# A change to a kernel

A Trainium2 kernel in Tile. Each change is traced through the code before it is run; then its result is given, and at the end why.

## The inputs

From the reference program:

~~~python
D_MODEL = 1024
BATCH = 1
SEQ = 512
DEPTH = 1
GRID_W = 64
CTX_LEN = 256
N_ADA = 6
DIFF_HEADS = 8
DIFF_DH = 64
Q_W = 2 * DIFF_HEADS * DIFF_DH
K_W = 2 * DIFF_HEADS * DIFF_DH
V_W = DIFF_HEADS * 2 * DIFF_DH
ATTN_OUT = V_W
Q_BLK = 128
ROPE_BASE = 10000.0
SGU_CHUNK = 128
SGU_GROUPS = 8
SGU_W = 1024
SGU_GROUP_W = SGU_W // SGU_GROUPS
Z_W = 2 * SGU_W
GATE_W = 2 * D_MODEL
IN_W = Q_W + K_W + V_W + Z_W + GATE_W
PEER_HEADS = 8
PEER_N_KEYS = 128
PEER_N_EXPERTS = PEER_N_KEYS * PEER_N_KEYS
PEER_TOPK = 16
PEER_PK_DIM = 128
PEER_Q_DIM = 2 * PEER_PK_DIM
PEER_BLK = 128
RMS_EPS = 1e-6
DEPTH_2 = 2
N_MIXERS = 2
RWKV_HEAD = 64
RWKV_HEADS = D_MODEL // RWKV_HEAD
DECAY_LORA = 64
AAA_LORA = 64
MV_LORA = 32
GATE_LORA = 160
GN_EPS = 64e-5
N_RWKV_BRANCHES = 6
ATT_HEADS = 16
QK_HEAD = 64
V_HEAD = 64
Q_LORA = 256
KV_LORA = 128
IDX_HEADS = 8
IDX_DIM = 64
TOPK_MAX = 256
Q_BLOCK = 128
DSA_IN = Q_LORA + KV_LORA + IDX_DIM + IDX_HEADS
REL_BUCKETS = 32
REL_MAX_DIST = 128
def setup_inputs(seed=0):
    out = dict(first_inputs(seed))
    for name, value in second_inputs(seed + 1).items():
        if name != "x":
            out[name + "_2"] = value
    return out
def setup_inputs(seed=0):
    import zlib
    import numpy as np
    out = dict(_drawn_inputs(seed))
    spreads = {}
    factors = {'g_pre_mix': 4.968,
     'g_post_mix': 6.045,
     'g_post_ffn': 8.0,
     'b_gate': 8.0,
     'lambda_q1': 4.087,
     'lambda_q2': 8.0,
     'lambda_k2': 3.921,
     'subln_g': 7.364,
     'sgu_ln_g': 7.849,
     'sgu_ln_b': 7.892,
     'sgu_b': 7.763,
     'rwkv_w1_2': 5.348,
     'rwkv_w2_2': 5.242,
     'rwkv_a0_2': 5.475,
     'rwkv_k_k_2': 8.0,
     'rwkv_k_a_2': 5.014,
     'rwkv_lnx_g_2': 8.0,
     'rwkv_lnx_b_2': 8.0,
     'dsa_q_norm_g_2': 8.0,
     'dsa_kv_norm_g_2': 8.0,
     'dsa_kidx_g_2': 8.0,
     'dsa_kidx_b_2': 8.0,
     'ffn_conv_b_2': 5.959}
    for name, (base, spread) in spreads.items():
        noise = np.random.default_rng([zlib.crc32(name.encode()), seed]).standard_normal(out[name].shape)
        drawn = base * np.exp(spread * noise) if base else spread * noise
        out[name] = __import__('jax').numpy.asarray(drawn.astype(out[name].dtype))
    for name, factor in factors.items():
        out[name] = (out[name] * factor).astype(out[name].dtype)
    return out
~~~

## The kernel

This version passes the check below. Parts that the changes do not touch are left out, as marked.

~~~python
import math
from contextlib import ExitStack
import numpy as np
import concourse.bass as bass
import concourse.tile as tile
from concourse import mybir
F32 = mybir.dt.float32
F32R = mybir.dt.float32r
BF16 = mybir.dt.bfloat16
U32 = mybir.dt.uint32
AF = mybir.ActivationFunctionType
OP = mybir.AluOpType
AX = mybir.AxisListType
PSUM = bass.MemoryType.PSUM
DRAM = bass.MemoryType.DRAM
D = 1024
S = 512
NCTX = 256
NTOK = S + NCTX
# ... lines 20 to 33 left out
def rope_perm():
    idx = []
    for g in range(4):
        for half in range(2):
            for h in range(4):
                base = (4 * g + h) * 64
                for f in range(32):
                    axis, j = divmod(f, 16)
                    idx.append(base + axis * 32 + half * 16 + j)
# ... lines 43 to 52 left out
def pack_cols(I):
    parts, off = [], 0
    def put(name, a):
# ... lines 56 to 58 left out
        parts.append(a)
# ... lines 60 to 79 left out
    I = {k: np.asarray(v) for k, v in I.items()}
# ... lines 81 to 161 left out
class WStream:
    def __init__(self, B, raw_bufs=3, bufs=4):
# ... lines 164 to 173 left out
        self.split = {}
# ... lines 175 to 190 left out
    def _split(self, more=True):
# ... lines 192 to 194 left out
        t, n = self.raws.pop(self.ns)
        h = self.hp.tile([128, 2048], F32R, name="wh", tag="wh")
        l = self.lp.tile([128, 2048], F32R, name="wl", tag="wl")
        self.B.split(t[:, :n], h[:, :n], l[:, :n], self.hi_eng, self.lo_eng)
        self.split[self.ns] = (h, l)
# ... lines 200 to 202 left out
    def pieces(self, n=4):
        self.prime()
        t, w = self.raws.pop(self.ns)
# ... lines 206 to 208 left out
        for i in range(n + 1):
            if i < n:
                e = slice(i * w // n, (i + 1) * w // n)
                self.B.split(t[:, e], h[:, e], None, self.hi_eng)
            if pe:
                self.B.split(t[:, pe], h[:, pe], l[:, pe], None, self.lo_eng)
# ... lines 215 to 217 left out
        self.split[self.ns] = (h, l)
# ... lines 219 to 223 left out
    def get(self):
# ... lines 225 to 228 left out
        return self.split.pop(i)
class Builder:
# ... lines 231 to 234 left out
    def pool(self, name, bufs=1, space=None, side=None):
# ... lines 236 to 241 left out
    def split(self, src, hi, lo, he="act", le="dve"):
        nc = self.nc
        if he == "act":
            nc.scalar.copy(hi, src)
        elif he == "dve":
            nc.vector.tensor_copy(hi, src)
        elif he == "pool":
            nc.gpsimd.tensor_scalar(hi, src, 1.0, 0.0, op0=OP.mult, op1=OP.add)
        if lo is None:
            return
        (nc.vector if le == "dve" else nc.gpsimd).tensor_tensor(lo, src, hi.bitcast(F32), op=OP.subtract)
    def mm3(self, ps, w, x, first, last):
        mm = self.nc.tensor.matmul
        mm(ps, w[0], x[0], start=first, stop=False)
        mm(ps, w[0], x[1], start=False, stop=False)
        mm(ps, w[1], x[0], start=False, stop=last)
    def gemm_t(self, slab, m, xh, xl, n0, n1, ps, between=None):
        h = slab[0].rearrange("p (k c) -> p k c", k=KT)
        l = slab[1].rearrange("p (k c) -> p k c", k=KT)
        c = slice(m * 128, m * 128 + 128)
        for k in range(KT):
            self.mm3(ps, (h[:, k, c], l[:, k, c]), (xh[:, k, n0:n1], xl[:, k, n0:n1]), k == 0, k == KT - 1)
            if between and k % 2:
                between()
    def gemm_n(self, slabs, xh, xl, t0, ps):
        kk = 0
        n = 4 * len(slabs)
        for s in slabs:
            h = s[0].rearrange("p (k c) -> p k c", k=4)
            l = s[1].rearrange("p (k c) -> p k c", k=4)
            for k in range(4):
                self.mm3(ps, (xh[:, kk, t0:t0 + 128], xl[:, kk, t0:t0 + 128]), (h[:, k], l[:, k]), kk == 0, kk == n - 1)
                kk += 1
    def acc_pool(self, c, bufs=4):
# ... lines 276 to 448 left out
    def residual(self, t, half, alpha, ps):
        for _ in self.residual_steps(t, half, alpha, ps):
            pass
    def residual_steps(self, t, half, alpha, ps):
        V, S_ = self.nc.vector, self.nc.scalar
        x, m = self.x[t], self.lnm[:, t]
        e = [slice(0, 512), slice(512, 1024)]
# ... lines 456 to 468 left out
    def flip(self, t, pool, tag="acc", x=None):
        ts_ = slice(t * 128, (t + 1) * 128)
        for q in range(2):
            k4 = slice(4 * q, 4 * q + 4)
# ... lines 473 to 475 left out
            self.split(p, self.xth[:, k4, ts_], self.xtl[:, k4, ts_])
    def last_gemm(self, a, slabs, nk, pool, tag, alpha, out=None):
        kt = nk // 2
        w = lambda half, k: [s[:, (k % kt) * 512:(k % kt) * 512 + 512] for s in slabs[2 * half + k // kt]]
        def gemm(t, half, ps=None, ks=None):
            ps = pool.tile([128, 512], F32, name=tag, tag=tag) if ps is None else ps
            for k in range(nk) if ks is None else ks:
                self.mm3(ps, a(k, t), w(half, k), k == 0, k == nk - 1)
            return ps
        first = [(0, 0), (0, 1), (1, 0)]
        ps = [gemm(*o, None, range(nk - 1)) for o in first] + [None]
        for (t, half), p in zip(first + [(1, 1)], ps):
# ... lines 488 to 492 left out
        for t, half in order:
# ... lines 494 to 500 left out
    def phase_in(self, cx):
# ... lines 502 to 508 left out
        with ExitStack() as c:
# ... lines 510 to 514 left out
            def load(n):
                w = wp.tile([128, 2048], F32, name="wada", tag="wada")
                nc.sync.dma_start(out=w, in_=A["ada_a"][n])
                ada.append(w.rearrange("p (k c) -> p k c", k=4))
# ... lines 519 to 531 left out
            def norm(i0, i1, name):
                for i in range(i0, i1):
                    S_.activation(junk, xt[i], AF.Square, accum_out=ss[:, i:i + 1])
                rs = self.rstd(sp, ss[:, i0:i1], 1.0 / D, RMS_EPS, name)
                for i in range(i0, i1):
                    V.tensor_scalar(xt[i], xt[i], rs[:, i - i0:i - i0 + 1], None, op0=OP.mult)
            norm(0, 4, "rs")
            for n in range(4):
# ... lines 540 to 547 left out
                if n == 1:
                    norm(4, 6, "rsc")
                if n > 0:
                    for k in range(4 * n - 4, min(4 * n, 8)):
# ... lines 552 to 554 left out
                        (V.tensor_copy if k % 2 else S_.copy)(xT[:, k], px)
# ... lines 556 to 567 left out
            for k in range(KT):
                h = xT[:, k]
                V.tensor_scalar(h, h, gs[:, k, 0:1], mc[:, k, 0:1], op0=OP.mult, op1=OP.add)
                self.split(h, self.hT_h[:, k], self.hT_l[:, k], "act", "pool" if k % 2 else "dve")
        def context():
            for k in range(KT):
# ... lines 574 to 579 left out
                self.split(h, hc[:, 0], hc[:, 1], "act", "pool")
# ... lines 581 to 583 left out
    def ada_rest(self, ctx):
# ... lines 585 to 598 left out
        for i in range(32):
            if i < 30:
                ws.append(load(i + 2))
            nc.vector.scalar_tensor_tensor(junk, ws.pop(0), 1.0, crow, op0=OP.mult, op1=OP.mult, accum_out=mt[:, i:i + 1])
# ... lines 603 to 614 left out
        for half in range(2):
# ... lines 616 to 621 left out
    def phase_proj(self, ctx):
# ... lines 623 to 627 left out
        self.d_k = self.dram.tile([16, 2, 64, NTOK], F32, name="d_k")
        self.d_v = self.dram.tile([2, 128, 6, 1024], F32, name="d_v")
        with ExitStack() as c:
            tp = c.enter_context(self.pool(name="sg_t", bufs=2))
            pp = c.enter_context(self.pool(name="sg_p", bufs=2, space=PSUM))
            with ExitStack() as cz:
# ... lines 634 to 663 left out
                def mix(j, u):
# ... lines 665 to 671 left out
                    self.split(mx, sgh[:, j], sgl[:, j], "act", "pool")
                us = []
                for j in range(10):
                    if j < 8:
# ... lines 676 to 681 left out
                        us.append(u)
                    if j > 1:
                        mix(j - 2, us.pop(0))
# ... lines 685 to 714 left out
            for _ in bg:
                pass
        with ExitStack() as c:
# ... lines 718 to 726 left out
            for which in range(2):
                for g in range(4):
# ... lines 729 to 734 left out
                    for m in range(2):
                        p = self.acc.tile([128, 512], F32, name="acc", tag="acc")
                        self.gemm_t(slab, m, hh, hl, 0, S, p)
                        ps.append(p)
                        if which:
                            pc = pp.tile([128, 512], F32, name="pc", tag="pc")
                            self.gemm_t(slab, m, hch, hcl, 0, NCTX, pc[:, 0:NCTX])
                            nc.scalar.copy(outs[m][:, 0:NCTX], pc[:, 0:NCTX])
# ... lines 743 to 749 left out
                    for m in range(2):
                        h = tp.tile([128, nt], F32R, name="qh", tag="qh")
                        l = tp.tile([128, nt], F32R, name="ql", tag="ql")
                        self.split(outs[m], h, l)
                        for s, a in ((0, h), (1, l)):
                            self.raw(nc.sync, dst[4 * g:4 * g + 4, s, 32 * m:32 * m + 32, :], a)
            for half in range(2):
                slabs = [ws.get(), ws.get()]
                cs = slice(half * 512, (half + 1) * 512)
                for t in range(6):
# ... lines 760 to 766 left out
                    self.split(ps, vh, vl)
# ... lines 768 to 787 left out
    def phase_attn(self, ctx):
# ... lines 789 to 793 left out
        with ExitStack() as c:
# ... lines 795 to 797 left out
            ap_ = c.enter_context(self.pool(name="at_a", bufs=1))
            sp = c.enter_context(self.pool(name="at_s", bufs=3))
            pp = c.enter_context(self.pool(name="at_p", bufs=2, space=PSUM))
            mp = c.enter_context(self.pool(name="at_m", bufs=2, space=PSUM))
            kp = c.enter_context(self.pool(name="at_k", bufs=3))
            ones = ap_.tile([128, 128], F32, name="ones")
            nc.gpsimd.memset(ones, 1.0)
            def load_v(h):
                v = vp.tile([128, 2, 6, 128], F32R, name="av", tag="av")
                for s in range(2):
                    self.raw(nc.sync, v[:, s], self.d_v[s, :, :, h * 128:(h + 1) * 128])
                return v
            def load_qk(j):
                q = qp.tile([128, 512], F32R, name="aq", tag="aq")
                k = kp.tile([128, 2, NTOK], F32R, name="ak", tag="ak")
                self.raw(nc.sync, q, self.d_q[j].rearrange("s d t -> (s d) t"))
                for s in range(2):
                    for r in range(2):
                        self.raw(nc.sync, k[64 * r:64 * r + 64, s], self.d_k[j, s])
                return q, k
            def scores(q, k, n):
                ps = pp.tile([128, NTOK], F32, name="sc", tag="sc", bufs=3)
                w = q[:, n % 4 * 128:n % 4 * 128 + 128]
                for a, b in ((0, 512), (512, NTOK)):
                    for s in range(2):
                        nc.tensor.matmul(ps[:, a:b], w, k[:, s, a:b], start=(s == 0), stop=(s == 1))
                return ps
            def largest(ps, st, j):
# ... lines 826 to 832 stand in the diff
                nc.vector.reciprocal(st[:, 6:8], st[:, 4:6])
                nc.vector.tensor_tensor(st[:, 7:8], st[:, 7:8], self.nlam, op=OP.mult)
                nc.gpsimd.tensor_scalar(p1, p1, st[:, 7:8], 0.0, op0=OP.mult, op1=OP.add)
            def combine(p0, p1, st, n):
                if n % 2:
                    nc.scalar.activation(p0, p0, AF.Copy, scale=st[:, 6:7])
                    nc.gpsimd.tensor_tensor(p0, p0, p1, op=OP.add)
                else:
                    nc.vector.scalar_tensor_tensor(p0, p0, st[:, 6:7], p1, op0=OP.mult, op1=OP.add)
            def turned(a):
                pts = []
                for r in range(2):
                    pt = mp.tile([128, 3, 128], F32, name="pt", tag="m")
                    for k in range(3):
                        kk = 3 * r + k
# ... lines 848 to 869 stand in the diff
            nc.scalar.preload_act_table_set("natural_log_exp_and_others")
# ... lines 871 to 882 stand in the diff
                        qk[2 * h + 2] = load_qk(2 * h + 2)
                        vs[h + 1] = load_v(h + 1)
                    for j in range(2):
                        ps[n, j] = scores(*qk[2 * h + j], n)
# ... lines 887 to 898 stand in the diff
                    largest(ps[n, 0], st[n], 0)
                    p[n, 0] = powers(ps.pop((n, 0)), st[n], 0)
                if 0 <= n - 1 < 32:
                    weights(p[n - 1, 1], st[n - 1])
# ... lines 903 to 914 stand in the diff
        nc, tc, A, ws = self.nc, self.tc, self.A, self.ws
        self.d_xn = self.dram.tile([4, 128, 1024], F32, name="d_xn")
        with ExitStack() as c:
            sp = c.enter_context(self.pool(name="mg_s", bufs=1))
            tp = c.enter_context(self.pool(name="mg_t", bufs=2))
            yh = sp.tile([128, 8, 512], F32R, name="yh")
            yl = sp.tile([128, 8, 512], F32R, name="yl")
            self.late = ExitStack()
            self.post_pools(self.late)
            for i in range(4):
                slab = ws.get()
                for m in range(2):
                    j = 2 * i + m
                    ga = tp.tile([128, 512], F32, name="mga", tag="mga")
                    ys = tp.tile([128, 512], F32, name="mys", tag="mys")
                    nc.scalar.dma_start(out=ga, in_=self.d_ga[j])
                    nc.scalar.dma_start(out=ys, in_=self.d_ys[j])
                    ps = self.acc.tile([128, 512], F32, name="acc", tag="acc")
                    self.gemm_t(slab, m, self.oh, self.ol, 0, S, ps)
                    nc.vector.tensor_tensor(ga, ps, ga, op=OP.mult)
                    nc.vector.tensor_tensor(ga, ga, ys, op=OP.add)
                    self.split(ga, yh[:, j], yl[:, j], "act", "pool" if j < 6 else "dve")
            self.h2h = self.big.tile([128, 8, 512], F32R, name="h2h", tag="bh")
# ... lines 938 to 951 left out
        tp = cl.enter_context(self.pool(name="mg_u", bufs=2, side="right"))
# ... lines 953 to 959 left out
    def post(self, t, half, ps):
        nc = self.nc
        sp, tp, gg, xr, y, ss = self.po
        e = slice(half * 512, (half + 1) * 512)
        x, y = xr[t], y[t]
        junk = tp.tile([128, 512], BF16, name="mjk", tag="mjk")
        nc.scalar.activation(junk, ps, AF.Square, accum_out=ss[:, t, half:half + 1])
# ... lines 967 to 974 left out
        nc.scalar.activation(y, x, AF.Square, accum_out=ss[:, t, 2:3])
        rs = self.rstd(tp, ss[:, t, 2:3], 1.0 / D, RMS_EPS, "mrs2")
        nc.scalar.activation(y, x, AF.Copy, scale=rs)
    def turn(self, t):
        nc = self.nc
        sp, tp, gg, xr, y, ss = self.po
        ts_ = slice(t * 128, (t + 1) * 128)
        for q in range(2):
            k4 = slice(4 * q, 4 * q + 4)
# ... lines 984 to 990 left out
            self.split(h, self.h2h[:, k4, ts_], self.h2l[:, k4, ts_], "act", "pool" if q else "dve")
    def to_t(self, tiles, scale, bias, hi, lo, tp):
        nc = self.nc
        for k in range(KT):
# ... lines 995 to 997 left out
            if scale is None:
                self.split(px, hi[:, k], lo[:, k])
            else:
                h = tp.tile([128, 512], F32, name="mga", tag="mga")
                nc.vector.tensor_scalar(h, px, scale[:, k:k + 1], bias[:, k:k + 1], op0=OP.mult, op1=OP.add)
                self.split(h, hi[:, k], lo[:, k], "act", "pool" if k % 2 else "dve")
    def phase_peer(self):
# ... lines 1005 to 1009 left out
        with ExitStack() as c:
# ... lines 1011 to 1018 left out
            with ExitStack() as cq:
# ... lines 1020 to 1029 left out
                def turned(t, qd, q):
# ... lines 1031 to 1034 left out
                    nc.scalar.copy(qT, pt)
                    return t, qd, qT
                def score(t, qd, qT):
# ... lines 1038 to 1041 left out
                    nc.scalar.copy(sc, ps)
# ... lines 1043 to 1045 left out
                for n in range(18):
                    qd, t = divmod(n, 4)
                    if n < 16:
# ... lines 1049 to 1057 left out
                        nc.scalar.copy(q, ps)
                        jk = tp.tile([128, 128], BF16, name="jk", tag="jk")
                        for b in range(4):
                            nc.scalar.activation(jk, q[:, b * 128:(b + 1) * 128], AF.Square, accum_out=ss[:, t, 4 * qd + b:4 * qd + b + 1])
                    if q2:
                        score(*q2.pop())
                    if q1:
                        q2.append(turned(*q1.pop()))
                    if n < 16:
                        q1.append((t, qd, q))
# ... lines 1068 to 1086 left out
            for _ in work:
# ... lines 1088 to 1092 left out
        with ExitStack() as c:
            pv = c.enter_context(self.pool(name="ex_p", bufs=4, space=PSUM))
            ap_ = c.enter_context(self.pool(name="ex_a", bufs=12))
# ... lines 1096 to 1100 left out
            def load(u):
                if u < 128:
# ... lines 1103 to 1108 left out
                    loaded.append((gt, h))
            def prep(i, acts):
                slab = ws.get() if i not in EARLY else None
                for m in range(2):
                    load(2 * i + m + AHEAD)
                    gt, h = loaded.pop(0)
# ... lines 1115 to 1120 left out
                    ah = ap_.tile([128, 512], F32R, name="ah", tag="ah")
                    al = ap_.tile([128, 512], F32R, name="al", tag="al")
                    self.split(h, ah, al, "act", "pool")
                    acts.append((ah, al))
# ... lines 1125 to 1130 left out
            for g in range(16):
# ... lines 1132 to 1135 left out
                if g == 15:
# ... lines 1137 to 1141 left out
                    def load_xn(t):
                        xn.append(fp.tile([128, 1024], F32, name="pxn", tag="pxn", bufs=2))
# ... lines 1144 to 1147 left out
                for dh in range(2):
# ... lines 1149 to 1151 left out
                    for t in range(4):
# ... lines 1153 to 1156 left out
                        for k in range(8):
# ... lines 1158 to 1162 left out
                            self.mm3(ps, a, w, k == 0, k == 7)
                        yt = y[t][:, dh * 512:(dh + 1) * 512]
                        if g == 0:
                            nc.scalar.copy(yt, ps)
# ... lines 1167 to 1170 left out
                        if last and t < 3:
                            for _ in post[t]:
# ... lines 1173 to 1176 left out
    def peer_post(self, t, sp, gg, xn):
# ... lines 1178 to 1180 left out
        e = slice(0, 512), slice(512, 1024)
        ss = sp.tile([128, 4], F32, name=f"yss{t}")
        for half in range(2):
            jk = sp.tile([128, 512], BF16, name="yjk", tag="yjk")
            S_.activation(jk, y[:, e[half]], AF.Square, accum_out=ss[:, half:half + 1])
# ... lines 1186 to 1196 left out
        for half, src in ((0, y[:, e[0]]), (1, y2)):
# ... lines 1198 to 1202 left out
    def shift_turn(self, t):
# ... lines 1204 to 1206 left out
        for q in range(2):
            k4 = slice(4 * q, 4 * q + 4)
# ... lines 1209 to 1211 left out
            nc.scalar.copy(xT[:, k4, a:b], px)
# ... lines 1213 to 1216 left out
    def route(self, ctx, val, idx, ss, iota, pp):
# ... lines 1218 to 1226 left out
        def choose(t):
# ... lines 1228 to 1264 left out
            for a in range(2):
                for h in range(0, 8, 2):
# ... lines 1267 to 1270 left out
                    pend.append((a, h, eq))
                    if len(pend) > 2:
                        reduce(*pend.pop(0))
# ... lines 1274 to 1286 left out
        def place():
            q, oa, ob = queue.pop(0)
# ... lines 1289 to 1294 left out
            nc.scalar.copy(gs[:, :, q % 8 * 4:q % 8 * 4 + 4].rearrange("p i t -> p t i"), pg)
            if q % 8 == 7:
                nc.sync.dma_start(out=self.d_g[q // 8], in_=blocks.pop(q // 8))
        def spread(q):
# ... lines 1299 to 1305 left out
            queue.append((q, oa, ob))
# ... lines 1307 to 1357 left out
    def rwkv_prep(self, c, rwc, pc, bon, chain):
# ... lines 1359 to 1371 left out
        def mixing(i, tmp, out, e=slice(0, 512)):
            fs = []
            for k in range(KT + 1):
                if k < KT:
                    if len(out) == k:
                        out.append([xp.tile([128, 512], F32R, name=n, tag=n) for n in ("xmh", "xml")])
                    f = tmp(k)
                    fs.append(f)
                    if i is not None:
                        V.scalar_tensor_tensor(f[:, e], xx[:, k, e], mixall[:, i, k:k + 1], xT[:, k, e], op0=OP.mult, op1=OP.add)
                    S_.copy(out[k][0][:, e], f[:, e])
# ... lines 1383 to 1386 left out
        def mixed(i, tmp):
            out = []
            for _ in mixing(i, tmp, out):
                pass
            return out
        def gt(slab, m, x, ps, first=True, last=True, beside=None):
            h = slab[0].rearrange("p (k c) -> p k c", k=KT)
            l = slab[1].rearrange("p (k c) -> p k c", k=KT)
            cs = slice(m * 128, m * 128 + 128)
            for k in range(KT):
                self.mm3(ps, (h[:, k, cs], l[:, k, cs]), x[k], first and k == 0, last and k == KT - 1)
                if beside is not None:
                    next(beside, None)
            if beside is not None:
                for _ in beside:
# ... lines 1402 to 1408 left out
        with ExitStack() as c2:
# ... lines 1410 to 1416 left out
            e0_, e1_ = slice(0, 384), slice(384, 512)
# ... lines 1418 to 1420 left out
            for _ in self.tail:
# ... lines 1422 to 1425 left out
            for k in range(KT):
                self.mm3(first[:, e0_], [a[:, k] for a in w0], [a[:, e0_] for a in x[k]], k == 0, k == KT - 1)
# ... lines 1428 to 1430 left out
            for _ in mixing(0, xa, x, e1_):
                pass
            for k in range(KT):
                self.mm3(first[:, e1_], [a[:, k] for a in w0], [a[:, e1_] for a in x[k]], k == 0, k == KT - 1)
# ... lines 1435 to 1442 left out
            def ranks():
                todo = [(i, k) for k in range(KT) for i in (3, 4)] + [(5, k) for k in range(KT)]
                ready = []
                for n, (i, k) in enumerate(todo + [(None, None)] * 2):
                    if i is not None:
# ... lines 1448 to 1451 left out
                        S_.copy(h, f)
                    if ready and n <= len(todo):
                        (V if n % 3 == 0 else G).tensor_tensor(ready[-1][3], ready[-1][4], ready[-1][2].bitcast(F32), op=OP.subtract)
                    if len(ready) == 2 or i is None:
                        i_, k_, *x = ready.pop(0)
                        w = low_w if i_ < 5 else gate_w
                        w = [a.rearrange("p (k c) -> p k c", k=KT)[:, k_] for a in w]
                        for m in ((0, 1) if i_ == 5 else (i_ - 3,)):
                            self.mm3(low_p[m + 1 if i_ == 5 else 0], [a[:, m * 128:m * 128 + 128] for a in w], x[:2],
                                     k_ == 0 and i_ != 4, k_ == KT - 1 and i_ != 3)
                        if (i_, k_) == (4, KT - 1):
                            u = lt.tile([128, 512], F32, name="lo", tag="lo")
                            S_.activation(u[0:64], low_p[0][0:64], AF.Tanh)
                            S_.copy(u[64:128], low_p[0][64:128])
                            self.split(u, uh, ul, le="pool")
                        if (i_, k_) == (5, KT - 1):
                            for m in range(2):
# ... lines 1469 to 1471 left out
                                self.split(u, h.bitcast(F32R), l.bitcast(F32R), le="pool")
                                for o, d in ((h, self.d_gh), (l, self.d_gl)):
                                    nc.sync.dma_start(out=d.bitcast(F32)[:, m], in_=o)
                    if i is not None:
                        ready.append((i, k, h, l, f))
# ... lines 1477 to 1480 left out
            for _ in range(2):
                next(low_steps)
            split = None
            for j in range(8):
# ... lines 1485 to 1495 left out
                for k in range(KT if j else 0):
                    if j == 7:
                        next(make, None)
                    self.mm3(ps, (h[:, k], l[:, k]), x[k], k == 0, k == KT - 1)
                    if j < 4 and PLAN[j][k] == "1":
                        next(low_steps, None)
                    if WPLAN[j] and WPLAN[j][k] == "1":
                        split = split or ws.pieces()
                        if next(split):
                            split = None
                if j == 2:
                    gate_w = ws.get()
                if j == 3:
                    for _ in low_steps:
                        pass
                o = lt.tile([128, 512], F32, name="lo", tag="lo")
                S_.copy(o, ps)
                nc.sync.dma_start(out=self.d_r[j], in_=o)
            for _ in make:
# ... lines 1515 to 1518 left out
        def value(half, t):
            ps = acc()
            for k in range(KT):
                sl = slabs[k // 4]
                w = [a.rearrange("p (k c) -> p k c", k=4)[:, k % 4] for a in sl]
                self.mm3(ps, [a[:, t * 128:(t + 1) * 128] for a in x[k]], w, k == 0, k == KT - 1)
                if k == KT - 1:
                    o = vp.tile([128, 512], F32, name="vo", tag="vo")
                    S_.copy(o, ps)
                    (nc.sync if half and t else S_).dma_start(out=self.d_rv[t, :, half * 512:(half + 1) * 512], in_=o)
                yield
        halves = ((0, slice(0, 64)), (1, slice(64, 128)))
        c8 = lambda a: a.rearrange("p (c t) -> p c t", c=8)
        with ExitStack() as c2:
# ... lines 1533 to 1542 left out
            sq, kk, f = (xT[:, i] for i in range(3))
# ... lines 1544 to 1546 left out
            def low(j, o, bias):
                ps = acc()
                cs = slice(j * 128, j * 128 + 128)
                self.mm3(ps, (slab2[0][:, cs], slab2[1][:, cs]), (uh, ul), True, True)
# ... lines 1551 to 1575 left out
            def spill(j):
                r, P, bk = st.pop(j)
# ... lines 1578 to 1582 left out
                for hp, rs in halves:
# ... lines 1584 to 1586 left out
                    S_.copy(bkn[:, :, hp], pt)
# ... lines 1588 to 1592 left out
                S_.copy(bon[:, :, 2 * j:2 * j + 2], pb[:, 0:8].rearrange("p (t h) -> p t h", h=2))
# ... lines 1594 to 1601 left out
            def spread():
                for _ in range(2):
                    next(beside, None)
            for j in range(9):
                if j < 8:
# ... lines 1607 to 1612 left out
                    S_.activation(sq, psk, AF.Square, scale=kcol)
# ... lines 1614 to 1620 left out
                if j == 8:
                    for _ in beside:
# ... lines 1623 to 1628 left out
                    for _ in range(6):
# ... lines 1630 to 1633 left out
                if j < 8:
                    pn = acc()
                    for t in range(4):
                        nc.tensor.matmul(pn[:, 2 * t:2 * t + 2], sq[:, t * 128:t * 128 + 128], bo[:, 0:128:64], start=True, stop=True)
# ... lines 1638 to 1641 left out
                    S_.copy(sq.rearrange("p (a d) -> p a d", d=64), rn.unsqueeze(2).to_broadcast([128, 8, 64]))
                for _ in sc_:
# ... lines 1644 to 1649 left out
                if j < 8:
                    pn = acc()
                    for t in range(4):
                        nc.tensor.matmul(pn[:, t * 128:t * 128 + 128], sq[:, t * 128:t * 128 + 128], self.ident, start=True, stop=True)
                if j > 0:
                    next(sp_, None)
                if j < 8:
# ... lines 1657 to 1662 left out
                    S_.copy(bk[:, :, 2], bk[:, :, 0])
# ... lines 1664 to 1670 left out
                    st[j].append(bk)
# ... lines 1672 to 1676 left out
        with ExitStack() as c2, ExitStack() as c3, ExitStack() as c4:
# ... lines 1678 to 1700 left out
            def turned():
                dst = self.d_ut.rearrange("c j h s t -> (c j h) s t")
                for b in range(4):
                    T = UT[b % 2]
                    S_.copy(T, U[:, 0:4096].rearrange("p (s t) -> p t s", t=64)[:, 16 * b:16 * b + 16])
# ... lines 1706 to 1711 left out
            for half in range(2):
                if half:
                    slabs = [ws.get(), ws.get()]
                for t in range(4):
# ... lines 1716 to 1720 left out
                    if (half, t) == (1, 1):
                        ws.pump(ws.ng + 2)
                        stored(nc.sync, slice(0, 16), slice(16, 32))
# ... lines 1724 to 1726 left out
                    if (half, t) < (1, 3):
                        for _ in value(half, t) if half or t else first:
# ... lines 1729 to 1731 left out
            stored(nc.sync, slice(32, 128))
            c4.close()
            chain.send(value(1, 3))
    def rwkv_chain(self, rwc, pc, bon, d_src):
        nc, A, ws = self.nc, self.A, self.ws
        V, G, S_ = nc.vector, nc.gpsimd, nc.scalar
        rows = (slice(0, 64), slice(64, 128))
# ... lines 1739 to 1752 left out
        def load(ci):
# ... lines 1754 to 1760 left out
            def rest():
                for hp in range(2):
                    S_.copy(R2[rows[1 - hp], :, hp], R1[rows[1 - hp], :, hp])
# ... lines 1764 to 1768 left out
        def by_pair(p, l, r):
            for j in range(8):
                for hp in range(2):
                    h64 = slice(64 * hp, 64 * hp + 64)
                    nc.tensor.matmul(p[rows[hp], j], l[:, j, h64], r[:, j, h64] if r.shape[2] == 128 else r[:, j], start=True, stop=True)
        def level(ci):
            p = pp.tile([128, 8, 64], F32, name="lv", tag="lv")
            by_pair(p, Ub, Yb[ci % 2])
            for r in range(2):
                S_.copy(Rb[ci % 2][rows[r], :, 64 * r:64 * r + 64], p[rows[r]])
            if ci < 7:
                load_inv(ci + 1)
        def read(ci, d, pY):
            RT, R1, R2 = d
            ts_ = slice(64 * (ci % 2), 64 * (ci % 2) + 64)
            for q in range(4):
                for h in range(4 * q, 4 * q + 4):
                    j, hp = divmod(h, 2)
# ... lines 1787 to 1790 left out
        e = slice(0, 512), slice(512, 1024)
        def gate(gh, gl):
            slab = ws.get()
            for t in range(4):
                o = op_.tile([128, 1024], F32, name="go", tag="ox", bufs=2)
                for half in range(2):
                    ps = self.acc.tile([128, 512], F32, name="acc", tag="acc")
                    for m in range(2):
                        cs = slice(m * 1024 + half * 512, m * 1024 + half * 512 + 512)
                        ts_ = slice(t * 128, t * 128 + 128)
                        self.mm3(ps, (gh[:, m, ts_], gl[:, m, ts_]), (slab[0][:, cs], slab[1][:, cs]), m == 0, m == 1)
                        if m:
                            S_.copy(o[:, e[half]], ps)
                        yield
                nc.sync.dma_start(out=self.d_gt[t], in_=o)
            tail.append(ws.pieces())
        hv = lambda a: a.rearrange("p (h n) -> p h n", h=8)
        h8 = slice(0, 8), slice(8, 16)
        def gated(t):
# ... lines 1810 to 1812 left out
            vg.append((v, g))
            for i in range(2):
                G.tensor_tensor(hv(v[:, e[i]]), hv(v[:, e[i]]), bon[:, t, h8[i]].unsqueeze(2).to_broadcast([128, 8, 64]), op=OP.mult)
# ... lines 1816 to 1822 left out
        def norm(t, pY):
            v, g = vg.pop()
            y = op_.tile([128, 1024], F32, name="oy", tag="oy")
            s6 = op_.tile([128, 16, 6], F32, name="os6", tag="os6")
            s = op_.tile([128, 2, 16], F32, name="os", tag="os")
            mv = op_.tile([128, 16, 2], F32, name="omv", tag="omv")
            hd = lambda h: slice(64 * h, 64 * h + 64)
            for i in range(2):
                for h in range(8 * i, 8 * i + 8):
                    V.bn_stats(s6[:, h], pY[:, hd(h)])
                yield
                for h in range(8 * i, 8 * i + 8):
                    V.bn_aggr(mv[:, h], s6[:, h])
                S_.activation(s[:, 0, h8[i]], mv[:, h8[i], 1], AF.Sqrt, bias=egn, scale=1.0)
                V.reciprocal(s[:, 1, h8[i]], s[:, 0, h8[i]])
                if i:
                    V.scalar_tensor_tensor(s[:, 0, h8[i]], mv[:, h8[i], 0], -1.0, s[:, 1, h8[i]], op0=OP.mult, op1=OP.mult)
                yield
            for i in range(2):
                for h in range(8 * i, 8 * i + 8):
                    if i:
                        S_.activation(y[:, hd(h)], pY[:, hd(h)], AF.Identity, bias=s[:, 0, h:h + 1], scale=s[:, 1, h:h + 1])
                    else:
                        V.tensor_scalar(y[:, hd(h)], pY[:, hd(h)], mv[:, h, 0:1], s[:, 1, h:h + 1], op0=OP.subtract, op1=OP.mult)
                    if h % 4 == 3:
                                yield
            for i in range(2):
                V.tensor_tensor(y[:, e[i]], y[:, e[i]], g[:, e[i]], op=OP.mult)
                yield
                V.tensor_tensor(y[:, e[i]], y[:, e[i]], v[:, e[i]], op=OP.add)
                yield
            fill.append(project(t, y))
        def project(t, y):
            if t == 0:
                while tail:
                    step(tail)
                slabs.extend(ws.get() for _ in range(4))
# ... lines 1860 to 1864 left out
            for q in range(2):
# ... lines 1866 to 1869 left out
                self.split(p, oh[:, 4 * q:4 * q + 4], ol[:, 4 * q:4 * q + 4])
                yield
            turned.append(t)
            if t == 0:
                self.lng, self.lnb = (self.row(op_, i, n, "lnrows") for i, n in ((0, "lng"), (1, "lnb")))
            for half in range(2):
                ps = self.acc.tile([128, 512], F32, name="acc", tag="acc")
                for k in range(KT):
                    w = [a.rearrange("p (k c) -> p k c", k=4)[:, k % 4] for a in slabs[2 * half + k // 4]]
                    self.mm3(ps, (oh[:, k], ol[:, k]), w, k == 0, k == KT - 1)
# ... lines 1880 to 1882 left out
                tail.append(self.residual_steps(t, half, DN_ALPHA, ps))
# ... lines 1884 to 1888 left out
        def step(gens):
            while gens and next(gens[0], 1):
                gens.pop(0)
# ... lines 1892 to 1911 left out
        fill.append(value)
        zeros = self.big.tile([128, 4, 8, 128], F32, name="zeros1", tag="bl")
        zp = right.enter_context(self.pool("rc_z1", side="right"))
        val.append([zp.tile([128, 8, 2, 64], F32, name="R1b"), zeros[:, 3].rearrange("p j (x t) -> p j x t", x=2)])
        Yb.append(zeros[:, 0])
        Rb.append(zeros[:, 1])
        Rs.append(state(zeros[:, 2]))
# ... lines 1919 to 1926 left out
        PLAN = [s.split() for s in ("f f ff ff f -", "r rf rf rf ff ff", "rf rf rf rf ff ff", "rf rf r rf ff ff")]
        for ci in range(8):
# ... lines 1929 to 1932 left out
            for h in range(16):
                j, hp = divmod(h, 2)
# ... lines 1935 to 1938 left out
            S_.copy(rh, ph)
# ... lines 1940 to 1943 left out
            S_.copy(z0, pz)
# ... lines 1945 to 1947 left out
            for i in range(3):
# ... lines 1949 to 1959 left out
                if i == 1:
# ... lines 1961 to 1964 left out
                    if ci % 2 == 0 and ci:
                        while len(turned) < ci // 2 - 1:
                            step(fill)
                        side.append(norm(ci // 2 - 1, pY))
# ... lines 1969 to 1979 left out
            if ci == 0:
# ... lines 1981 to 1987 left out
                fill.append(gate(gh, gl))
# ... lines 1989 to 1992 left out
            if ci < 2:
                tail.append(ws.pieces())
            if ci % 2:
                while side:
                    step(side)
                side.append(gated(ci // 2))
# ... lines 1999 to 2012 left out
        opened.append(1)
        side.append(norm(3, pY))
        fill.append(flips())
# ... lines 2016 to 2021 left out
    def phase_ffn(self, i):
        nc, ws = self.nc, self.ws
        V = nc.vector
        with ExitStack() as c:
            self.acc_pool(c)
            ap_ = c.enter_context(self.pool(name="ff_a", bufs=10))
# ... lines 2028 to 2036 left out
            def conv(f, m, ps):
                o = f + 22 * m
                u = ub[2 * (f % 2) + m]
                nc.scalar.copy(u[:, 2:514], ps)
# ... lines 2041 to 2045 left out
            def gated(g, v):
                nc.scalar.activation(g, g, AF.Silu)
                V.tensor_tensor(g, g, v, op=OP.mult)
                ah = ap_.tile([128, 512], F32R, name="ah", tag="ah")
                al = ap_.tile([128, 512], F32R, name="al", tag="al")
                self.split(g, ah, al, "act", "pool")
                return ah, al
            def unit(f):
                slab = ws.get()
                r = []
                for m in range(2):
                    ps = acc()
                    self.gemm_t(slab, m, self.xth, self.xtl, 0, S, ps)
                    r.append(conv(f, m, ps))
                return gated(*r)
            bias = self.bias(c, tp) if i == 0 else None
            pss = [[acc(), acc()] for _ in range(2)]
            slabs = [ws.get(), ws.get()]
            for half in range(2):
                e = slice(256 * half, 256 * half + 256)
# ... lines 2066 to 2075 left out
            for g in range(3):
                for _ in range((8, 8, 4)[g]):
                    acts.append(unit(f))
# ... lines 2079 to 2082 left out
                if g == 2:
# ... lines 2084 to 2086 left out
                    self.last_gemm(a, [ws.get() for _ in range(4)], nk, pv, "pv", 1.0, out)
                    ws.ahead = 2
                    break
                for dh in range(2):
                    slabs = [ws.get(), ws.get()]
                    for t in range(4):
                        ps = pv.tile([128, 512], F32, name="pv", tag="pv")
                        for k in range(nk):
                            kt = nk // 2
                            w = [s[:, (k % kt) * 512:(k % kt) * 512 + 512] for s in slabs[k // kt]]
                            self.mm3(ps, a(k, t), w, k == 0, k == nk - 1)
                        xt = self.x[t][:, dh * 512:(dh + 1) * 512]
                        V.scalar_tensor_tensor(xt, xt, DN_ALPHA if g == 0 else 1.0, ps, op0=OP.mult, op1=OP.add)
    def phase_dsa(self):
# ... lines 2101 to 2105 left out
        with ExitStack() as c:
            op_ = c.enter_context(self.pool(name="da_o", bufs=1))
            vs = op_.tile([128, 4, 1024], F32, name="vs")
# ... lines 2109 to 2111 left out
            with ExitStack() as c1:
                with ExitStack() as c2:
                    self.acc_pool(c2)
                    bg, load = self.dsa_in(c1, vs, negm, c2.enter_context(self.pool(name="da_pt", bufs=4, space=PSUM)))
                self.dsa_att(c1, vs, negm, identb, load, bg)
# ... lines 2117 to 2119 left out
            self.last_gemm(lambda k, t: (self.xth[:, k, t * 128:(t + 1) * 128], self.xtl[:, k, t * 128:(t + 1) * 128]),
                           [ws.get() for _ in range(4)], KT, self.acc, "acc", DN_ALPHA)
            ws.ahead = 2
            ws.hi_eng, ws.lo_eng = "act", "dve"
    def dsa_in(self, c, vs, negm, pt):
# ... lines 2125 to 2138 left out
        tp = c1.enter_context(self.pool(name="da_t", bufs=2))
# ... lines 2140 to 2148 left out
        tsl = [slice(t * 128, (t + 1) * 128) for t in range(4)]
        def norm(t, ps):
            h, s = hs[t], ss[:, t]
            S_.copy(h, ps)
            S_.activation(jk, ps[:, 0:256], AF.Square, accum_out=s[:, 0:1], scale=1.0 / 16)
            S_.activation(jk[:, 0:128], ps[:, 256:384], AF.Square, accum_out=s[:, 1:2])
            V.bn_stats(st[:, t], h[:, 384:448])
            V.bn_aggr(s[:, 6:8], st[:, t])
            V.tensor_scalar(wi[:, t], h[:, 448:456], 8 ** -0.5 * 64 ** -0.5, None, op0=OP.mult)
            S_.activation(s[:, 2:3], s[:, 0:1], AF.Sqrt, bias=self.eps_col(1e-6), scale=1.0)
            S_.activation(s[:, 3:4], s[:, 1:2], AF.Sqrt, bias=self.eps_col(1e-6), scale=1.0 / 128)
            S_.activation(s[:, 4:5], s[:, 7:8], AF.Sqrt, bias=self.eps_col(1e-5), scale=1.0)
            V.reciprocal(s[:, 2:5], s[:, 2:5])
            V.tensor_scalar(h[:, 448:512], h[:, 384:448], s[:, 6:7], s[:, 4:5], op0=OP.subtract, op1=OP.mult)
            V.tensor_scalar(h[:, 384:448], h[:, 384:448], s[:, 6:7], s[:, 4:5], op0=OP.subtract, op1=OP.mult)
            V.tensor_scalar(h[:, 256:384], h[:, 256:384], s[:, 3:4], None, op0=OP.mult)
            V.tensor_scalar(h[:, 0:256], h[:, 0:256], s[:, 2:3], None, op0=OP.mult)
        def turn(t):
# ... lines 2167 to 2174 left out
            self.split(f, ch[:, :, tsl[t]], cl[:, :, tsl[t]])
        def index_q(w, half):
            e = slice(256 * half, 256 * half + 256)
            for j in range(4):
                ps = acc()
                for k in range(2):
                    cs = slice(k * 512 + j * 128, k * 512 + j * 128 + 128)
                    self.mm3(ps[:, 0:256], (w[0][:, cs], w[1][:, cs]), (ch[:, k, e], cl[:, k, e]), k == 0, k == 1)
                self.split(ps[:, 0:256], iqh[:, j, e], iql[:, j, e])
        def step(n):
            for _ in range(n):
                next(bg, None)
        def scores(i, steps=0):
            n = 128 * (i + 1)
            sc = ip.tile([128, n], F32, name=f"sco{i}")
            for h in range(8):
                j, r = h // 2, slice(64 * (h % 2), 64 * (h % 2) + 64)
                ps = acc()
                self.mm3(ps[:, 0:n], (iqh[r, j, tsl[i]], iql[r, j, tsl[i]]), (ch[r, 3, 0:n], cl[r, 3, 0:n]), True, True)
# ... lines 2194 to 2203 left out
        ready = []
        def select():
            started = []
            def rounds(i):
# ... lines 2208 to 2218 left out
                ready.append(i)
            both = [rounds(1)]
            while both:
# ... lines 2222 to 2224 left out
                if sco[2] is not None and not started:
                    started.append(rounds(2))
# ... lines 2227 to 2276 left out
        for _ in scores(1):
# ... lines 2278 to 2288 left out
        for _ in scores(2, 1):
# ... lines 2290 to 2307 left out
    def dsa_att(self, c, vs, negm, identb, load, bg):
# ... lines 2309 to 2315 left out
        tp = c.enter_context(self.pool(name="db_t", bufs=2))
# ... lines 2317 to 2320 left out
        def score(h, tiles, d):
            q, k, b = d
            nt, at = len(tiles), starts[len(tiles)]
# ... lines 2324 to 2416 left out
~~~

## The check

Each version is built for the chip and then run in the instruction-level simulator with its race detector on. The run must end, and the outputs must be finite and agree with the reference within bounds. A version can fail by a data race, a semaphore race, a deadlock, NaN or inf, wrong values, a read of memory that it has not written, or a refusal by the build. The simulator fills memory that was never written with NaN and refuses most reads of bytes that still belong to an earlier tile. Tile gives a tile its slot at its first write; tiles of one tag take their slots in the order in which the code first writes them, while other ready work may be reordered; a deadlock over slots is found when the kernel is built. The race detector takes semaphore waits and drains, with what follows from them, as order. Queue order serves between TensorE's matmuls and transposes, except in the row-tile case below; on another engine it does not order a compute instruction's write after an earlier compute instruction's read, whatever the distance. It also counts as data races, when nothing orders them, two engines on one PSUM bank and 32-partition quadrant, reads included; two matmuls from different row tiles of one tiling mode into one bank and quadrant; and two Pool instructions in which different Q7 cores both read or both write the same 16 partitions, the cores being counted from each operand's start partition. A wait on an engine's compute instruction covers its earlier compute instructions. Most reads of SBUF or PSUM bytes last written under another tensor's name are refused, padding included.

## Change 1, to the kernel above

~~~diff
--- before.py
+++ after.py
@@ -826,7 +826,7 @@
                 nc.vector.tensor_reduce(st[:, j:j + 1], ps, axis=AX.X, op=OP.max)
                 nc.vector.tensor_scalar(st[:, 2 + j:3 + j], st[:, j:j + 1], -0.125, None, op0=OP.mult)
             def powers(ps, st, j):
-                p = tp.tile([128, NTOK], F32, name=f"pe{j}", tag=f"pe{j}", bufs=3)
+                p = tp.tile([128, NTOK], F32, name=f"pe{j}", tag=f"pe{j}", bufs=3 - j)
                 nc.scalar.activation(p, ps, AF.Exp, bias=st[:, 2 + j:3 + j], scale=0.125, accum_out=st[:, 4 + j:5 + j])
                 return p
             def weights(p1, st):
@@ -848,22 +848,21 @@
                         nc.tensor.transpose(pt[:, k], a[:, kk * 128:(kk + 1) * 128], self.ident)
                     pts.append(pt)
                 return pts
-            def values(h, ath, atl):
-                v = vs.pop(h)
-                ps = mp.tile([128, 512], F32, name="pav", tag="m")
+            def values(h, half, ath, atl):
+                if half == 0:
+                    ends[h] = [tp.tile([128, 512], F32, name=n, tag=n) for n in ("sq", "o32")]
+                e = slice(256 * half, 256 * half + 256)
+                ps = mp.tile([128, 256], F32, name="pav", tag="m")
                 for k in range(6):
-                    self.mm3(ps, (v[:, 0, k], v[:, 1, k]), (ath[:, k], atl[:, k]), k == 0, k == 5)
-                sq = tp.tile([128, 512], F32, name="sq", tag="sq", bufs=1)
-                o = tp.tile([128, 512], F32, name="o32", tag="o32", bufs=1)
-                nc.scalar.activation(sq, ps, AF.Square)
-                nc.scalar.copy(o, ps)
-                return h, sq, o
+                    self.mm3(ps, (vs[h][:, 0, k], vs[h][:, 1, k]), (ath[:, k], atl[:, k]), k == 0, k == 5)
+                sq, o = ends[h]
+                nc.scalar.copy(o[:, e], ps)
+                nc.gpsimd.tensor_tensor(sq[:, e], o[:, e], o[:, e], op=OP.mult)
             def norm(h, sq, o):
                 pn = mp.tile([128, 512], F32, name="pn", tag="m")
                 nc.tensor.matmul(pn, ones, sq, start=True, stop=True)
                 nc.scalar.activation(sq, pn, AF.Ln, bias=self.eps_col(RMS_EPS), scale=1.0 / 128)
                 nc.scalar.activation(sq, sq, AF.Exp, scale=-0.5)
-                return h, sq, o
             def store(h, sq, o):
                 nc.vector.scalar_tensor_tensor(o, o, sg8, sq, op0=OP.mult, op1=OP.mult)
                 self.split(o, self.oh[:, h], self.ol[:, h], "act", "pool")
@@ -871,12 +870,13 @@
             qk = {0: load_qk(0), 1: load_qk(1)}
             vs = {0: load_v(0)}
             ps, p, st, ends = {}, {}, {}, {}
-            for n in range(38):
+            ready = []
+            for n in range(39):
                 h, qt = divmod(n, 4)
                 if 0 <= n - 3 < 32:
                     h3, qt3 = divmod(n - 3, 4)
-                    if qt3 == 0:
-                        at = (ap_.tile([128, 6, 512], F32R, name="ath", tag="ath"), ap_.tile([128, 6, 512], F32R, name="atl", tag="atl"))
+                    if qt3 % 2 == 0:
+                        at = [ap_.tile([128, 6, 256], F32R, name=i, tag=i, bufs=2) for i in ("ath", "atl")]
                     pts = turned(p[n - 3, 0])
                 if n < 32:
                     if qt == 0 and h < 7:
@@ -887,12 +887,14 @@
                     st[n] = sp.tile([128, 8], F32, name="st", tag="st")
                     if qt == 3 and h < 7:
                         qk[2 * h + 3] = load_qk(2 * h + 3)
+                if ready:
+                    values(*ready.pop())
                 if (n - 1, 1) in ps:
                     largest(ps[n - 1, 1], st[n - 1], 1)
                 if 0 <= n - 3 < 32:
                     p.pop((n - 3, 0))
                     for r in range(2):
-                        self.split(pts[r], *(a[:, 3 * r:3 * r + 3, qt3 * 128:qt3 * 128 + 128] for a in at))
+                        self.split(pts[r], *(a[:, 3 * r:3 * r + 3, qt3 % 2 * 128:qt3 % 2 * 128 + 128] for a in at))
                 if (n - 1, 1) in ps:
                     p[n - 1, 1] = powers(ps.pop((n - 1, 1)), st[n - 1], 1)
                 if n < 32:
@@ -903,12 +905,14 @@
                 for i in (n - 1, n - 2):
                     if 0 <= i < 32 and i % 2 == i - n + 2:
                         combine(p[i, 0], p.pop((i, 1)), st.pop(i), i)
-                if n >= 3 and qt3 == 3 and n < 35:
-                    ends[n] = values(h3, *at)
-                if n - 1 in ends:
-                    norm(*ends[n - 1])
-                if n - 2 in ends:
-                    store(*ends.pop(n - 2))
+                if 0 <= n - 3 < 32 and qt3 % 2:
+                    ready.append((h3, qt3 // 2, *at))
+                hn, q = divmod(n - 8, 4)
+                if q == 0 and 0 <= hn < 8:
+                    norm(hn, *ends[hn])
+                hn, q = divmod(n - 9, 4)
+                if q == 0 and 0 <= hn < 8:
+                    store(hn, *ends.pop(hn))
         self.dump("o", lambda d: d[0], self.oh.bitcast(F32))
         self.dump("o", lambda d: d[1], self.ol.bitcast(F32))
     def phase_merge(self, ctx):
~~~

### Trace

1. The hunks, in order.
- `powers`: tag `pe1` goes from 3 slots to 2; `pe0` stays at 3.
- `values`: one half of 256 queries per call. It uses a [128, 256] PSUM tile of tag `m`. The tiles `sq` and `o32` are made once per head, without `bufs=1`. The square moves from ACT to Pool, and `vs.pop(h)` becomes `vs[h]`. `norm` returns nothing.
- Loop: `range(39)`, a list `ready`, and `at` as [128, 6, 256] with two slots per tag, made when `qt3` is even.
- `values(*ready.pop())` now stands after the scores and before the splits of `pts`. The split column becomes `qt3 % 2 * 128`.
- Tail: `ready.append`, `norm` at n = 4h+8, `store` at n = 4h+9.

2. Are two `pe1` slots enough? `p[i, 1]` is first written at trip i+1. `combine` takes i when `i % 2 == i - n + 2`, so an odd i goes at n = i+1 and an even i at n = i+2. For i = 0: written at n = 1, combined at n = 2. For i = 1: written and combined at n = 2. Both are live at n = 2, which makes two. `p[2, 1]` is written at n = 3, after both combines in code. The maximum is two, so two slots suffice.

3. `pe0` keeps three slots. `p[0,0]` is written at n = 0, combined at n = 2 and transposed by `turned(p[n - 3, 0])` at n = 3, ahead of `powers` for `p[3,0]` in the code. Nothing changes for this tag.

4. Indices by hand.
- n = 3: h3 = 0, qt3 = 0, new `at` A, columns 0:128.
- n = 4: qt3 = 1, columns 128:256 of A, `ready` = (0, 0, A).
- n = 5: `values(0, 0, A)`; qt3 = 2 makes `at` B.
- n = 6: the rest of B, `ready` = (0, 1, B).
- n = 7: `values(0, 1, B)`; h3 = 1, qt3 = 0 makes `at` C, in A's slot.
- n = 8: `norm(0)`. n = 9: `store(0)`.
- Middle, h = 4: values at 21 and 23, norm at 24, store at 25.
- Last, h = 7: `ready` at 32 and 34, values at 33 and 35, norm at 36 (28 = 4·7), store at 37. Trip 38 does nothing.

The list never holds more than one entry. Half 0 covers queries 0 to 255, agreeing with `e = slice(256 * half, 256 * half + 256)`. Both halves of `sq` and `o` are written before the ones matmul reads all 512 columns.

5. Can `values` read an `at` that is partly filled or overwritten? A is complete after n = 4. C takes A's slot at n = 7, and A's last readers are the matmuls of n = 5, so Tile's release orders that. At n = 7 the matmuls read B while the splits fill C: different slots.

6. PSUM. `sc` is 3072 bytes, two banks, times 3 gives six banks. Tag `m` has 2 one-bank slots, so the total is 8. A [128, 256] F32 tile is padded to a bank; the slot count does not change. Each accumulation group starts with `k == 0` and has its bank alone, so clearing the bank's bits hurts no other group.

7. Is there a slot deadlock in tag `m`? At n = 5 `turned` writes `pt0` and `pt1` and fills both slots. The third `m` tile, `pav`, is then first written before `self.split(pts[r], ...)` in code order. The matmul needs `pt0` released, which needs the ACT copy and the DVE subtract of the split. Those stand later in the code, behind `nc.scalar.copy(o[:, e], ps)` on ACT. In strict code order ACT would hold `copy(o)`, which waits for `pav`, which waits for the split behind it: a cycle.

8. That cycle exists only if ACT must keep code order. The copy of `o` depends on the matmul, so it is not ready. The split copy depends on the transposes and on a free `at` slot. B's slot is free at n = 5, and C's slot at n = 7 waits only for `values` of n = 5. The split is therefore ready work and may be scheduled ahead. The order of first writes in the tag, `pt0`, `pt1`, `pav`, then the next `pt0`, is kept. The real dependences run transposes → split → `pav` → `copy(o)`, with no edge back from the split to `pav`. The same holds at n = 4h+5 and 4h+7. At n = 33, `turned` takes i = 30 with the same pattern; at n = 35 no `pts` are made. At n = 4h+8, `pn` comes after the splits. The graph has no cycle; the build has to reorder around a blocked matmul.

9. `sq` and `o32` across heads: `values(1, 0)` at n = 9 comes before `store(0)` in the same trip. Two heads are live in code order. The default `bufs` of `tp` is in a left-out line; the former explicit `bufs=1` suggests it is more than 1. With one slot, `o` of head 1 would wait for `store(0)`, which needs only `norm(0)` from n = 8 and its own engines. That would be another reorderable wait, not a cycle.

10. V tiles: does leaving the entry in `vs` keep a slot? The release follows a tile's accessors, not the dictionary; `qk` keeps its entries as well. Readers of `v(h)` now end at 4h+7 instead of 4h+6. `v(h+2)` is requested at 4h+4 on `nc.sync`, and next on that queue is `load_qk(2h+5)` at 4h+7, first needed by the scores of n = 4h+8. The last readers of `v(h)` need q and k loads issued earlier, at 4h and 4h+3. No circle forms even with two V slots.

11. Operands. The Pool multiply reads `o` and writes `sq`, all SBUF, with PSUM evacuated by ACT, so the Trainium skill's PSUM page rule that GpSimd cannot touch PSUM is kept. All its operands start at partition 0, so each Q7 core stays on its own 16 partitions. The split's DVE subtract has one PSUM input and one SBUF input. The matmul has 128 stationary columns and 256 moving columns. ACT's overwrite of `sq` in `norm` follows the ones matmul through `pn`.

12. Names: `n` and `i` inside the list comprehensions are local to them. `q` from `divmod` shadows nothing read later in the loop. `ends[h]` is `[sq, o]`, matching the parameters of `norm` and `store`.

13. Space per partition: `ath` and `atl` were 12288 bytes each and are now 2 × 6144 each, equal. `pe1` gives back 3072. `sq` and `o32` grow by 4096 if the default is 2, so the net is +1024. The total cannot be formed from the printed lines.

14. Weighing: indices, lifetimes and operand rules hold. The riskiest new access is the first write of `pav` while `pt0` and `pt1` hold both `m` slots. It is closed by `self.split(pts[r], ...)`, which depends on nothing in `values` of that trip. A lesser risk is the kilobyte of growth. The forecast is a pass, with a slot deadlock at build or lack of space as the remaining risks.

Verdict before the run: it passes the check (chance of passing: 77 in 100).

### Result

The version deadlocked.

~~~text
DeadlockException: Deadlock detected!
Tile pav_3367 (needed by I-3368, InstMatmult from kernel.py::255) is waiting for a slot of tag 'm' of pool 'at_m' (bufs=2); all of that tag's slots are held by pt_3346, pt_3350.
Tile av_3312 (needed by I-3313, InstDMACopy from kernel.py::300) is waiting for a slot of tag 'av' (without tag= or offset=, a tile's tag is its name) of pool 'at_v' (bufs=2); all of that tag's slots are held by av_3179, av_3189.
If the tiles on a line above must be live at the same time, raise bufs= for their tag or give some of them another tag.
  line 2417, in kernel: with tile.TileContext(nc) as tc:
~~~

## Trying a fix

Step 7 found this cycle. pav_3367 is the tile of the first values call, at n = 5; pt_3346 and pt_3350 are that trip's two transposes, holding both slots of tag m. av_3312 is load_v(2), waiting for the v tiles that the blocked values calls would read.

~~~diff
--- before.py
+++ after.py
@@ -888,6 +888,4 @@
                     if qt == 3 and h < 7:
                         qk[2 * h + 3] = load_qk(2 * h + 3)
-                if ready:
-                    values(*ready.pop())
                 if (n - 1, 1) in ps:
                     largest(ps[n - 1, 1], st[n - 1], 1)
@@ -896,4 +894,6 @@
                     for r in range(2):
                         self.split(pts[r], *(a[:, 3 * r:3 * r + 3, qt3 % 2 * 128:qt3 % 2 * 128 + 128] for a in at))
+                if ready:
+                    values(*ready.pop())
                 if (n - 1, 1) in ps:
                     p[n - 1, 1] = powers(ps.pop((n - 1, 1)), st[n - 1], 1)
~~~

Both splits now stand before the copy of o on ACT, so pt0 and pt1 can be released before pav needs a slot. TensorE keeps transposes, scores, values. At n = 7 tile C needs only the readers of n = 5, and v(0) is freed after values(0, 1). Left are SBUF space and the default bufs of tp, likely 2: with one slot, values at n = 9 would wait for store(0) behind it. Chance of passing: 84 in 100.

The patched version passed the check.

The run confirms that moving `values` below the splits ends the deadlock, with the load of v(2) left in its place; the patched version was not run on a chip. It also shows that space and the default `bufs` of `tp`, a left-out line that the forecast guessed at, do not stop this version. The patch cures the fault and gives up the place directly after the scores. The tail of the trip would be another place.

## Why change 1 failed

A tile of a full tag gets its slot only when the accessors of an earlier tile can be ordered: the release follows a tile's accessors, and slots are given at the first write, in code order within a tag. Here the last of those accessors are the splits, written after `values(*ready.pop())`. The message does not show what kept them from being ordered; likely it was their place behind `nc.scalar.copy(o[:, e], ps)` on ACT.

Before the change, `values` and `norm` took their `m` slots after the splits of the trip, and nothing between `turned` and the splits wrote a tile of that tag.

The `av` line is a consequence. The patched version still requests v(2) at n = 4, with v(0) read until n = 7, and builds, because the matmuls that free v(0) can be reached.

On a chip. The build stops while the instructions are being ordered, so no program exists and nothing reaches a chip.

The trace in hindsight. Step 8 went wrong. Step 7 had written out the right circle, and step 8 dismissed it with "may be scheduled ahead". Step 14 then rested the pass on that. The code before the change gave the contrast: it never needed such reordering in tag `m`.

Step 10's "No circle forms even with two V slots" holds: in the failing version the load of v(2) only waits behind the circle of tag `m`, since `values(0, 1)`, which frees v(0), comes after the blocked `pav`. Step 9 closed another wait by the same reordering argument as step 8, for the case of one slot; no run tested that case knowingly. The index counts of step 4, the `pe1` count of step 2 and the bank count of step 6 hold.

To carry over. When a change moves a tile's first write ahead of the readers that free its tag, count the live tiles at that line in code order. If every slot is held by tiles whose last reader is written later, a later reader alone is not proof of a deadlock, since the load of v(2) at n = 4 builds that way. If those readers also stand on their engine behind work that needs the blocked tile, as the split copies stand behind `nc.scalar.copy(o[:, e], ps)`, and that engine must keep code order, expect a deadlock.
